# A change to a kernel

A Trainium2 kernel in Tile for eight cores. Each change is traced through the code before it is run; then its result is given, and at the end why.

## The inputs

From the reference program:

~~~python
D_MODEL = 1024
BATCH = 1
SEQ = 256
DEPTH = 2
N_BRANCH = 4
BRANCH_WIDTH = D_MODEL // 4
EPS = 1e-6
CONV_CH = BRANCH_WIDTH
CONV_K = 31
GLA_HEADS = 4
GLA_DV = BRANCH_WIDTH // GLA_HEADS
GLA_DK = GLA_DV // 2
GLA_RANK = 16
GLA_TAU = 16.0
GLA_CHUNK = 64
ATT_HEADS = 4
ATT_KV_HEADS = 2
ATT_HD = BRANCH_WIDTH // ATT_HEADS
ATT_GROUP = ATT_HEADS // ATT_KV_HEADS
WINDOW = 128
ATT_BLOCK = 128
ROPE_THETA = 500000.0
ROPE_DIM = ATT_HD // 4
POOL_WIDTHS = (2, 4, 8, 16)
POOL_GROUP = BRANCH_WIDTH // len(POOL_WIDTHS)
D_FF = 4 * D_MODEL
IN_SPLITS = (
    2 * CONV_CH,
    GLA_HEADS * GLA_DK,
    GLA_HEADS * GLA_DK,
    GLA_HEADS * GLA_DV,
    GLA_HEADS * GLA_DV,
    2 * GLA_RANK,
    ATT_HEADS * ATT_HD,
    ATT_KV_HEADS * ATT_HD,
    ATT_KV_HEADS * ATT_HD,
    len(POOL_WIDTHS) * POOL_GROUP,
    N_BRANCH * D_MODEL,
)
D_IN = int(sum(IN_SPLITS))
IN_OFFSETS = [int(o) for o in np.cumsum(IN_SPLITS)[:-1]]
_first_inputs = setup_float32
~~~

The reference program's inputs, by name, type and shape, before any split over the cores:

~~~text
x: bfloat16 [1, 256, 1024]
norm_mix_g: bfloat16 [2, 1024]
w_in: bfloat16 [2, 1024, 6176]
conv_w: bfloat16 [2, 31, 256]
conv_b: bfloat16 [2, 256]
conv_ln_g: bfloat16 [2, 256]
conv_ln_b: bfloat16 [2, 256]
gla_w_up: bfloat16 [2, 2, 16, 128]
gla_b_up: bfloat16 [2, 2, 128]
gla_norm_g: bfloat16 [2, 256]
attn_sink: bfloat16 [2, 4]
pool_w: bfloat16 [2, 4, 64, 64]
pool_scale: bfloat16 [2, 256]
w_branch: bfloat16 [2, 4, 256, 1024]
w_out: bfloat16 [2, 1024, 1024]
norm_ffn_g: bfloat16 [2, 1024]
w_ffn_up: bfloat16 [2, 1024, 4096]
w_ffn_down: bfloat16 [2, 4096, 1024]
final_norm_g: bfloat16 [1024]
~~~

## The kernel

This version passes the check below. Parts that the changes do not touch are left out, as marked.

~~~python
import numpy as np
import ml_dtypes
import concourse.bass as bass
from concourse import mybir
from concourse.dve_ops import TENSOR_MUL_SAT
BF = mybir.dt.bfloat16
F32 = mybir.dt.float32
ACT = mybir.ActivationFunctionType
ALU = mybir.AluOpType
AX = mybir.AxisListType
L = 2
T = 256
# ... lines 13 to 15 left out
GCLAMP = 2.0 ** 57
# ... lines 17 to 25 left out
def _bf(a):
    return np.ascontiguousarray(np.asarray(a, dtype=np.float32).astype(ml_dtypes.bfloat16))
def _tables():
    t = np.arange(T)
    ident = np.eye(128, dtype=np.float32)
    U = np.zeros((2, 128, 2, 4, T), np.float32)
    SM = np.zeros((2, 128, 2, 2, 128), np.float32)
    AM = np.zeros((2, 128, T), np.float32)
    for half in range(2):
        for ch in range(2):
            s = half * 128 + ch * 64
            fwd = (t[:, None] <= t[None, :]).astype(np.float32)
            uf = fwd - fwd[:, s + 31][:, None]
            uf[:, s + 64:] = 0
            bwd = (t[:, None] >= t[None, :]).astype(np.float32)
            ub = bwd - bwd[:, s + 32][:, None]
            ub[:, :s] = 0
            for d, u in ((0, uf), (1, ub)):
                U[half, :, :, d * 2 + ch, :] = u.reshape(2, 128, T).transpose(1, 0, 2)
        i = half * 128 + np.arange(128)
        mf = (t[:, None] <= i[None, :]).astype(np.float32)
        mb = (t[:, None] >= i[None, :]).astype(np.float32)
        SM[half, :, 0, :, :] = mf.reshape(2, 128, 128).transpose(1, 0, 2)
        SM[half, :, 1, :, :] = mb.reshape(2, 128, 128).transpose(1, 0, 2)
        AM[half] = np.where(np.abs(i[:, None] - t[None, :]) <= 128, 0.0, -1e30)
    BAND = np.zeros((4, 128, 2, T), np.float32)
    for g, w in enumerate((2, 4, 8, 16)):
        lo = np.clip(t - w // 2, 0, T)
        hi = np.clip(t + w // 2, 0, T)
        b = ((t[:, None] >= lo[None, :]) & (t[:, None] < hi[None, :])) / (hi - lo)[None, :]
        b = b - np.eye(T)
        BAND[g] = b.reshape(2, 128, T).transpose(1, 0, 2)
    inv = 1.0 / (500000.0 ** (np.arange(0, 16, 2, dtype=np.float32) / 16))
    ang = t.astype(np.float32)[:, None] * inv[None, :].astype(np.float32)
    cos, sin = np.cos(ang).T, np.sin(ang).T
    RC = np.ones((128, T), np.float32)
    RS = np.zeros((128, T), np.float32)
    RC[64:72], RC[72:80] = cos, cos
    RS[64:72], RS[72:80] = -sin, sin
    PM = np.zeros((128, 64), np.float32)
    for i in range(8):
        PM[64 + i + 8, i] = 1.0
        PM[64 + i, i + 8] = 1.0
    REPK = np.zeros((128, 128), np.float32)
    REPQ = np.zeros((128, 2, 128), np.float32)
    for g in range(4):
        for d in range(32):
            REPK[32 + d, g * 32 + d] = 1.0
            REPQ[d, g % 2, g * 32 + d] = 1.0
    DEL = np.zeros((128, 32), np.float32)
    for p in range(128):
        DEL[p, p % 32] = 1.0
    ROPE = np.stack([RC, RS], 1)
    hm0 = (np.arange(128) % 32 < 16).astype(np.float32)
    HMASK = np.stack([hm0, 1 - hm0], 1)
    ROPEH = np.stack([np.concatenate([ROPE, ROPE[:, :, h * 128:h * 128 + 128]], 2) for h in range(2)], 0)
    CEN = np.zeros((128, 2, 2, 128), np.float32)
    for a in range(2):
# ... lines 84 to 90 stand in the diff
def kernel(tc, ins, outs):
    nc = tc.nc
    nc_ = nc
    V, S, G, PE, SP = nc.vector, nc.scalar, nc.gpsimd, nc.tensor, nc.sync
    tab = {k: nc.inline_tensor(v, name="tab_" + k) for k, v in _tables().items()}
    pid = nc.partition_id()
    head = pid // 2
    half = pid % 2
    kvh = pid // 4
    out = outs[0]
    with (
        tc.sbuf_pool(name="cst", bufs=1) as cst,
# ... lines 103 to 105 left out
        tc.psum_pool(name="ps", bufs=8) as pp,
    ):
        def ps(name):
            return pp.tile([128, 512], F32, name=name, tag="ps")
        gb = {}
        for l in range(L):
            gb["cv", l] = ap.tile([128, 2, T], BF, name=f"g_cv{l}")
            gb["pl", l] = ap.tile([128, 2, T], BF, name=f"g_pl{l}")
            gb["at", l] = ap.tile([128, 4, 128], BF, name=f"g_at{l}")
            gb["gl", l] = ap.tile([128, 4, 128], BF, name=f"g_gl{l}")
            gb["mg", l] = ap.tile([128, 8, T], BF, name=f"g_mg{l}")
# ... lines 117 to 121 left out
        S.preload_act_table_set("natural_log_exp_and_others")
        x0 = cst.tile([128, 2, 1024], BF, name="x0")
        idt = cst.tile([128, 128], BF, name="idt")
        ident = idt[:]
        SP.dma_start(out=idt[:], in_=tab["SMALL"][:, 0:128])
        SP.dma_start(out=x0[:, 0, :], in_=ins["x"][0, 0:128, :])
        S.dma_start(out=x0[:, 1, :], in_=ins["x"][0, 128:256, :])
        gcol = cst.tile([128, 8], BF, name="gcol")
        S.dma_start(out=gcol[:], in_=ins["norm_mix_g"][0].rearrange("(k p) -> p k", p=128))
        small = cst.tile([128, 610 + 2 * T], BF, name="small")
        S.dma_start(out=small[:, 128:610 + 2 * T], in_=tab["SMALL"][:, 128:610 + 2 * T])
        PM = small[:, 128:192]
        REPK = small[:, 192:320]
        REPQ = small[:, 320:576].rearrange("p (c n) -> p c n", c=2)
        DEL = small[:, 576:608]
        HM = small[:, 608:610]
        CEN = small[:, 610:610 + 2 * T].rearrange("p (c d n) -> p c d n", c=2, d=2)
        W = {}
        wA, wG = [], []
        for l in range(L):
            t = wts.tile([128, 8, 640], BF, name=f"wA{l}")
            V.memset(t[:, :, 128:160], 0.0)
            V.memset(t[:, :, 256:288], 0.0)
            wA.append(t)
            wG.append(wts.tile([128, 8, 4, 128], BF, name=f"wG{l}"))
        def pair(t, c0, stride, n):
            return t[:, :, c0:c0 + 2 * stride].rearrange("p k (a s) -> p k a s", a=2)[:, :, :, 0:n]
        def win_dmas(l, eng):
            w = ins["w_in"][l].rearrange("(k p) n -> p k n", p=128)
            def src(off, stride, n):
                return w[:, :, bass.ds(off, n)], w[:, :, bass.ds(off + stride, n)]
            def ld(dst, off, n):
                eng.dma_start(out=dst, in_=w[:, :, bass.ds(off, n)])
            t = wA[l]
            ld(t[:, :, 0:32], 256 + 32 * pid, 32)
            eng.dma_start(out=t[:, :, 64:96], in_=w[:, :, 1280:1312])
            ld(t[:, :, 32:64], 640 + 32 * head, 32)
            ld(t[:, :, 96:128], 32 * pid, 32)
            ld(t[:, :, 160:224], 1568 + 64 * kvh, 64)
            ld(t[:, :, 224:256], 512 + 32 * head, 32)
            ld(t[:, :, 288:352], 1312 + 64 * head, 64)
            ld(t[:, :, 352:416], 768 + 64 * head, 64)
            ld(t[:, :, 416:480], 1696 + 64 * kvh, 64)
            ld(t[:, :, 480:544], 1824 + 64 * head, 64)
            ld(t[:, :, 544:608], 1024 + 64 * head, 64)
        def gate_dmas(l, eng):
            w = ins["w_in"][l].rearrange("(k p) n -> p k n", p=128)
            for n in (0, 3, 2, 1):
                eng.dma_start(out=wG[l][:, :, n, :], in_=w[:, :, bass.ds(2080 + 1024 * n + 128 * pid, 128)])
        wup = wts.tile([128, L, 64], BF, name="wup")
        wupt = wts.tile([128, L, 32], BF, name="wupt")
        sk = wts.tile([128, L], BF, name="sk")
        gng = wts.tile([128, L, 64], BF, name="gng")
        pw = wts.tile([64, L, 32], BF, name="pw")
        pc_ = wts.tile([32, 2 * L], BF, name="pcv")
        cwb = wts.tile([128, L, 256], BF, name="cwb")
        lng = wts.tile([128, 2, L, 2], BF, name="lng")
# ... lines 179 to 190 stand in the diff
            i = ins
            for g in range(4):
                n = 256 if g < 3 else 224
                eng.dma_start(out=cwb[32 * g:32 * g + 32, :, 0:n], in_=i["conv_w"][:, 8 * g:8 * g + n // 32, :].rearrange("l m c -> l (m c)").partition_broadcast(32))
            for d in range(2):
                eng.dma_start(out=wup[64 + 16 * d:80 + 16 * d, :, d * 32:d * 32 + 32], in_=i["gla_w_up"][:, d, :, bass.ds(32 * head, 32)].rearrange("l r k -> r l k"))
            eng.dma_start(out=wup[96:97, :, :].rearrange("o l (d k) -> o l d k", d=2), in_=i["gla_b_up"][:, :, bass.ds(32 * head, 32)].unsqueeze(0))
            eng.dma_start(out=pc_[:, 0:L], in_=i["conv_b"].rearrange("l c -> c l"))
            eng.dma_start(out=sk[:], in_=i["attn_sink"][:, bass.ds(head, 1)].rearrange("l o -> (l o)").partition_broadcast(128))
            eng.dma_start(out=BD[:].rearrange("p a b -> p (a b)"), in_=tab["BAND"][bass.ds(head, 1)].rearrange("o p n -> p (o n)"))
            eng.dma_start(out=pw[:].unsqueeze(1), in_=i["pool_w"][:, bass.ds(head, 1), :, bass.ds(32 * half, 32)].rearrange("l o c d -> c o l d"))
            eng.dma_start(out=pc_[:, L:2 * L], in_=i["pool_scale"][:, bass.ds(64 * head + 32 * half, 32)].rearrange("l c -> c l"))
            eng.dma_start(out=gng[:], in_=i["gla_norm_g"][:, bass.ds(64 * head, 64)].partition_broadcast(128))
            eng.dma_start(out=lng[:, 0], in_=i["conv_ln_g"].rearrange("l (p j) -> p l j", j=2))
            eng.dma_start(out=lng[:, 1], in_=i["conv_ln_b"].rearrange("l (p j) -> p l j", j=2))
            eng.dma_start(out=gn[:, 0:L], in_=i["norm_ffn_g"][:, bass.ds(128 * pid, 128)].rearrange("l c -> c l"))
# ... lines 207 to 213 stand in the diff
                V.tensor_tensor(out=D[:, l], in0=cwb[:, l, :].rearrange("p (m c) -> p m c", m=8), in1=DEL.unsqueeze(1).to_broadcast([128, 8, 32]), op=ALU.mult)
        def prep_fs():
            V.tensor_scalar(out=fs[:, 0:2], in0=sk[:], scalar1=-1.0, scalar2=0.0, op0=ALU.mult, op1=ALU.add)
            V.tensor_copy(fs[:, 2:4], sk[:])
            V.tensor_copy(fs[0:32, 6:8], pc_[:, 0:L])
        def prep_fs2():
            V.tensor_copy(fs[0:32, 4:6], pc_[:, L:2 * L])
            V.tensor_copy(fs[:, 8:16], lng[:].rearrange("p a l j -> p (a l j)"))
            V.tensor_copy(fs[:, 16:20], gn[:])
        Y0, Yp, BW, wo, wu, wd = [], [], [], [], [], []
        for l in range(L):
            Y0.append(wts.tile([128, 2, 2, 128], BF, name=f"Y0{l}"))
# ... lines 226 to 230 left out
        def branch_dmas(l, eng):
            wb = ins["w_branch"][l]
            eng.dma_start(out=Y0[l][:].rearrange("p n j d -> p n (j d)"), in_=wb[0:4:3].rearrange("n (p j) d -> p n (j d)", j=2))
            for p0 in range(0, 128, 16):
                hh = p0 // 32
                eng.dma_start(out=Yp[l][p0:p0 + 16].rearrange("p n j d -> p n (j d)"), in_=wb[1:3, 64 * hh:64 * hh + 64, :].rearrange("n (p j) d -> p n (j d)", j=4))
        def branch_prep(l, e):
            for a in range(2):
                for n in range(2):
                    e.tensor_scalar(out=BW[l][:, n, a].rearrange("p j d -> p (j d)"), in0=Yp[l][:, n].rearrange("p j d -> p (j d)"), scalar1=hm[:, a:a + 1], scalar2=None, op0=ALU.mult)
        def ffn_dmas(l, eng):
            eng.dma_start(out=wo[l][:], in_=ins["w_out"][l].rearrange("(k p) n -> p k n", p=128))
            eng.dma_start(out=wu[l][:], in_=ins["w_ffn_up"][l].rearrange("(k p) n -> p k n", p=128))
            eng.dma_start(out=wd[l][:], in_=ins["w_ffn_down"][l].rearrange("(k p) n -> p k n", p=128))
        hm = cst.tile([128, 2], F32, name="hm")
        win_dmas(0, SP)
        ht_dmas(S)
        small_dmas(G)
# ... lines 249 to 258 stand in the diff
        V.memset(onesm[:], 1.0 / 256)
        P1 = []
        UB = []
        for l in range(L):
            t = ap.tile([128, T], BF, name=f"P1_{l}")
            V.memset(t[96:128, :], 0.0)
            V.memset(t[96:97, :], 1.0)
            P1.append(t)
            u = ap.tile([128, 264], BF, name=f"UB{l}")
            UB.append(u)
            u0 = ap.tile([32, 296], BF, name=f"U0{l}")
            V.memset(u0[:], 0.0)
            UB.append(u0)
        def rsq(out_t, in_ap, scale, power, name):
            sh = list(in_ap.shape)
            lt = wk.tile(sh, F32, name=name + "_ln", tag=f"ln{sh[0]}_{sh[1]}")
            S.activation(out=lt[:], in_=in_ap, func=ACT.Ln, scale=scale, bias=EPS)
            S.activation(out=out_t, in_=lt[:], func=ACT.Exp, scale=power)
        def sigm(out_ap, in_ap, name, scale=-1.0, bias=0.0):
            sh = list(in_ap.shape)
            n = int(np.prod(sh[1:]))
            e = wk.tile([sh[0], n], F32, name=name + "_e", tag=f"sg{sh[0]}_{n}")
# ... lines 281 to 286 stand in the diff
            for _ in range(n):
                PE.matmul(w[:, 0:c], lhsT=ident, rhs=src, start=True, stop=True)
        shared = [t[:] for t in gb.values()]
        with tc.collective(replica_groups=RG, shared_outs=shared, sems=len(gb)) as cc:
            sem = {k: s for k, s in zip(gb, cc.sems)}
            def send(key, src, pat, kind="repeat", **sizes):
                kw = {kind: pat}
                if sizes:
                    kw["sizes"] = sizes
                inc = cc.remote_dma_broadcast_einops(gb[key][:], src, remote_sem=sem[key], **kw)
                cc.wait_inc(sem[key], inc, acquire=[gb[key][:]])
            xres = ap.tile([128, T], F32, name="xres0")
            xo = cst.tile([128, 2, 128], BF, name="xo")
            xg = ap.tile([128, 8, T], BF, name="xgT0")
            sscol = ap.tile([128, 2], F32, name="sscol0")
            dgx = ap.tile([128, 2, 128], BF, name="dgx")
            rb_ps = ps("rb0")
            for b in range(2):
                sqj = wk.tile([128, 1024], BF, name="sqj", tag="dpl")
                S.activation(out=sqj[:], in_=x0[:, b, :], func=ACT.Square, accum_out=sscol[:, b:b + 1])
            for q in range(2):
                tp = pp.tile([128, 4, T], BF, name=f"tpx{q}", tag="ps")
                for b in range(2):
                    for k in range(4):
                        PE.transpose(tp[:, k, b * 128:(b + 1) * 128], x0[:, b, (q * 4 + k) * 128:(q * 4 + k + 1) * 128], ident)
                V.tensor_tensor(out=xg[:, q * 4:q * 4 + 4, :], in0=tp[:], in1=gcol[:, q * 4:q * 4 + 4].unsqueeze(2).to_broadcast([128, 4, T]), op=ALU.mult)
            for b in range(2):
                V.tensor_scalar(out=dgx[:, b, :], in0=ident, scalar1=sscol[:, b:b + 1], scalar2=None, op0=ALU.mult)
            for b in range(2):
                PE.matmul(rb_ps[:, b * 128:(b + 1) * 128], lhsT=ones[:], rhs=dgx[:, b, :], start=True, stop=True)
            PE.matmul(rb_ps[:, T:T + 128], lhsT=ones[:], rhs=dgx[:, bass.ds(half, 1), :].rearrange("p o n -> p (o n)"), start=True, stop=True)
            for b in range(2):
                PE.matmul(rb_ps[:, 384 + b:385 + b], lhsT=dgx[:, b, :], rhs=ones[:, 0:1], start=True, stop=True)
            V.tensor_copy(xo[:], x0[:, :, bass.ds(pid * 128, 128)])
            for l in range(L):
                wa, wg = wA[l], wG[l]
                rbt = wk.tile([128, 386], F32, name=f"rbt{l}", tag="rbt")
# ... lines 324 to 339 stand in the diff
                za = wk.tile([128, 128], F32, name=f"za{l}", tag="za")
# ... lines 341 to 444 stand in the diff
                V.tensor_scalar(out=dg[:], in0=ident, scalar1=mx[:, 5:6], scalar2=None, op0=ALU.mult)
# ... lines 446 to 466 stand in the diff
                PE.transpose(yt[0:64, 0:128], yb[:], ident)
# ... lines 468 to 483 stand in the diff
                    for i in range(2):
                        PE.matmul(yc[:, j * T:(j + 1) * T], lhsT=CEN[:, i, j, :], rhs=cv[:, i, :], start=i == 0, stop=i == 1)
                y2 = wk.tile([128, 2, T], BF, name=f"y2{l}", tag="y2")
                S.activation(out=y2[:].rearrange("p a b -> p (a b)"), in_=yc[:], func=ACT.Square)
                pv = ps(f"pv{l}")
                for j in range(2):
# ... lines 490 to 507 stand in the diff
                        for j in range(2):
                            PE.matmul(pb[:, 0:T], lhsT=Y0[l][:, n // 3, j, :], rhs=src[:, j, :], start=j == 0, stop=j == 1)
                    else:
                        src = gb[key, l]
                        for a in range(2):
                            for j in range(4):
                                PE.matmul(pb[:, a * 128:(a + 1) * 128], lhsT=BW[l][:, n - 1, a, j, :], rhs=src[:, j, :], start=j == 0, stop=j == 3)
                    tm = wk.tile([128, T], F32, name=f"tm{l}{n}", tag=f"tm{n}")
                    V.tensor_tensor(out=tm[:], in0=pb[:, 0:T], in1=gt[:, n, :], op=ALU.mult)
                    tms.append(tm)
                    if len(tms) in (2, 3):
                        G.tensor_tensor(out=tms[-1][:], in0=tms[-1][:], in1=tms[-2][:], op=ALU.add)
# ... lines 520 to 526 stand in the diff
                        PE.transpose(tp[:, b * 128:(b + 1) * 128], xo[:, b, :], ident)
                    S.copy(xres[:], tp[:, 0:T])
                def publish(p, xold, xname, gcol_, kx, ks, nm):
                    xog = wk.tile([128, T], F32, name=f"xog{nm}", tag="xog")
                    V.tensor_scalar(out=xog[:], in0=xold[:], scalar1=gcol_, scalar2=None, op0=ALU.mult)
                    xs = wk.tile([128, T], BF, name=f"xs{nm}", tag="xs")
                    V.scalar_tensor_tensor(out=xs[:], in0=p[:, 0:T], scalar=gcol_, in1=xog[:], op0=ALU.mult, op1=ALU.add)
                    send(kx, xs[:], "R p f -> S p R f")
                    xr = ap.tile([128, T], F32, name=xname)
                    V.tensor_tensor(out=xr[:], in0=p[:, 0:T], in1=xold[:], op=ALU.add)
                    sq = wk.tile([128, T], BF, name=f"sq{nm}", tag="sq")
                    S.activation(out=sq[:], in_=xr[:], func=ACT.Square)
                    pq = ps(f"pq{nm}")
                    PE.matmul(pq[0:1, 0:T], lhsT=ones[:, 0:1], rhs=sq[:], start=True, stop=True)
# ... lines 541 to 547 stand in the diff
                for k in range(8):
                    PE.matmul(pw_[:, 0:T], lhsT=wo[l][:, k, :], rhs=mgA[:, k, :], start=k == 0, stop=k == 7)
                xm = publish(pw_, xres, f"xm{l}", fs[:, 16 + l:17 + l], ("xf", l), ("sf", l), f"f{l}")
                xf = gb["xf", l]
                pf = ps(f"pf{l}")
# ... lines 553 to 558 stand in the diff
                    for k in range(8):
                        PE.matmul(pu[:, 0:T], lhsT=wu[l][:, k, m * 128:(m + 1) * 128], rhs=xf[:, k, :], start=k == 0, stop=k == 7)
                    rl = wk.tile([128, T], BF, name=f"rl{l}{m}", tag=f"rl{m % 2}")
                    S.activation(out=rl[:], in_=pu[:, 0:T], func=ACT.Relu)
# ... lines 563 to 570 stand in the diff
                    if pdn[m] is None:
                        pdn[m] = ps(f"pdn{l}{m}")
                    for k in ks:
                        PE.matmul(pdn[m][:, 0:T], lhsT=wd[l][:, k, m * 128:(m + 1) * 128], rhs=a2[:, k, :], start=k == 0, stop=k == 3)
                    if ks[-1] == 3:
                        (S.copy if m % 2 else V.tensor_copy)(dpl[:, m, :], pdn[m][:, 0:T])
                for m in range(3):
# ... lines 578 to 582 left out
                send(("dn", l), dpl[:], "R p S f -> S p R f", kind="rearrange")
                warm(dpl[:, 7, :], 14, f"wdn{l}")
                pr8 = ps(f"pr8{l}")
                dn = gb["dn", l]
                for r in range(8):
                    PE.matmul(pr8[:, 0:T], lhsT=ident, rhs=dn[:, r, :], start=r == 0, stop=r == 7)
                xres = publish(pr8, xm, f"xres{l + 1}", fs[:, 18 + l:19 + l], ("xn", l), ("sn", l), f"n{l}")
                xg = gb["xn", l]
                if l + 1 < L:
                    sn = gb["sn", l]
                    rb_ps = ps(f"rb{l + 1}")
                    PE.matmul(rb_ps[:, 0:T], lhsT=ones[0:8, :], rhs=sn[:], start=True, stop=True)
                    PE.matmul(rb_ps[:, T:384], lhsT=ones[0:8, :], rhs=sn[:, bass.ds(half * 128, 128)], start=True, stop=True)
# ... lines 596 to 598 left out
            pfc = ps("pfc")
# ... lines 600 to 602 left out
            rsq(rfc[:], pfc[:, 0:2], 1.0 / 1024, -0.5, "rf")
            ov = out[0].rearrange("(b p) d -> p b d", p=128)
            for b in range(2):
                ot = pp.tile([128, 1024], BF, name=f"ot{b}", tag="ps")
                for k in range(8):
                    PE.transpose(ot[:, k * 128:(k + 1) * 128], xg[:, k, b * 128:(b + 1) * 128], ident)
                os_ = wk.tile([128, 1024], BF, name=f"os{b}", tag=f"os{b}")
                V.tensor_scalar(out=os_[:, 0:512], in0=ot[:, 0:512], scalar1=rfc[:, b:b + 1], scalar2=None, op0=ALU.mult)
                S.activation(out=os_[:, 512:1024], in_=ot[:, 512:1024], func=ACT.Copy, scale=rfc[:, b:b + 1])
                SP.dma_start(out=ov[:, b, :], in_=os_[:])
~~~

## The check

Each version is built for the chip and then run in the instruction-level simulator with its race detector on. The run must end, and the outputs must be finite and agree with the reference within bounds. A version can fail by a data race, a semaphore race, a deadlock, NaN or inf, wrong values, a read of memory that it has not written, or a refusal by the build. The simulator fills memory that was never written with NaN and refuses most reads of bytes that still belong to an earlier tile. Tile gives a tile its slot at its first write; tiles of one tag take their slots in the order in which the code first writes them, while other ready work may be reordered; a deadlock over slots is found when the kernel is built.

## Change 1, to the kernel above

~~~diff
--- before.py
+++ after.py
@@ -84,7 +84,8 @@
         for b in range(2):
             CEN[:, a, b, :] = (np.eye(128) if a == b else 0) - 1.0 / 256
     return dict(
-        HT=_bf(np.concatenate([U.reshape(2, 128, 2048), SM.reshape(2, 128, 512), AM, ROPEH.reshape(2, 128, 768)], 2)),
+        HT=_bf(np.concatenate([U.reshape(2, 128, 2048), SM.reshape(2, 128, 512), AM], 2)),
+        RP=_bf(ROPEH.reshape(2, 128, 768)[:, 64:80]),
         BAND=_bf(BAND).reshape(4, 128, 2 * T),
         SMALL=_bf(np.concatenate([ident, PM, REPK, REPQ.reshape(128, 256), DEL, HMASK, CEN.reshape(128, 512)], 1)),
     )
@@ -179,12 +180,14 @@
         gn = wts.tile([128, 2 * L], BF, name="gn")
         fs = wts.tile([128, 32], F32, name="fs")
         D = wts.tile([128, L, 8, 32], BF, name="D")
-        HT = cst.tile([128, 2048 + 512 + 256 + 768], BF, name="HT")
+        HT = cst.tile([128, 2048 + 512 + 256], BF, name="HT")
+        RH = cst.tile([128, 2, 384], BF, name="RH")
+        V.memset(RH[64:128, 0, :], 1.0)
+        V.memset(RH[64:128, 1, :], 0.0)
         BD = cst.tile([128, 2, T], BF, name="BD")
         U = HT[:, 0:2048].rearrange("p (a b c) -> p a b c", a=2, b=4)
         SM = HT[:, 2048:2560]
         AM = HT[:, 2560:2816]
-        RH = HT[:, 2816:3584].rearrange("p (a b) -> p a b", a=2)
         V.memset(wup[:], 0.0)
         V.memset(cwb[96:128, :, 224:256], 0.0)
         def small_dmas(eng):
@@ -207,7 +210,8 @@
             eng.dma_start(out=gn[:, L:L + 1], in_=i["norm_mix_g"][1, bass.ds(128 * pid, 128)].unsqueeze(1))
             eng.dma_start(out=gn[:, L + 1:L + 2], in_=i["final_norm_g"][bass.ds(128 * pid, 128)].unsqueeze(1))
         def ht_dmas(eng):
-            for a, b in ((2816, 3584), (0, 2048), (2048, 2816)):
+            eng.dma_start(out=RH[64:80].rearrange("p c n -> p (c n)"), in_=tab["RP"][bass.ds(half, 1)].rearrange("o p n -> p (o n)"))
+            for a, b in ((0, 2048), (2048, 2816)):
                 eng.dma_start(out=HT[:, a:b], in_=tab["HT"][bass.ds(half, 1), :, a:b].rearrange("o p n -> p (o n)"))
         def prep_D():
             for l in range(L):
@@ -249,10 +253,6 @@
         gate_dmas(0, SP)
         branch_dmas(0, SP)
         ffn_dmas(0, SP)
-        win_dmas(1, SP)
-        gate_dmas(1, SP)
-        branch_dmas(1, SP)
-        ffn_dmas(1, SP)
         ones = cst.tile([128, 128], BF, name="ones")
         V.memset(ones[:], 1.0)
         onesm = cst.tile([128, 128], BF, name="onesm")
@@ -281,6 +281,8 @@
             S.activation(out=e[:], in_=in_ap, func=ACT.Exp, scale=scale, bias=bias)
             S.activation(out=e[:], in_=e[:], func=ACT.Ln, bias=1.0)
             S.activation(out=out_ap, in_=e[:], func=ACT.Exp, scale=-1.0)
+        def touch(dst, src):
+            V.tensor_copy(dst, src)
         def warm(src, n, name):
             w = ps(name)
             c = src.shape[1]
@@ -324,16 +326,23 @@
                 rsq(rbt[:], rb_ps[:, 0:386], 1.0 / 1024, -0.5, f"rb{l}")
                 rbc = rbt[:, 0:T]
                 rcol = rbt[:, 384:386]
+                if l == 1:
+                    touch(wG[1][0:1, 0, 0, 0:1], rbt[0:1, 0:1])
+                    gate_dmas(1, SP)
                 p1 = ps(f"p1_{l}")
                 for k in range(8):
                     PE.matmul(p1[0:96, 0:T], lhsT=wa[:, k, 0:96], rhs=xg[:, k, :], start=k == 0, stop=k == 7)
                 P1s = P1[l]
                 V.tensor_tensor(out=P1s[0:96, :], in0=p1[0:96, 0:T], in1=rbc[0:96, :], op=ALU.mult)
+                cs = wk.tile([32, T], BF, name=f"cs{l}", tag="cs")
+                V.tensor_scalar(out=cs[:], in0=P1s[0:32, :], scalar1=-44.0, scalar2=None, op0=ALU.max)
                 p2 = ps(f"p2_{l}")
                 for k in range(8):
                     PE.matmul(p2[:, 0:T], lhsT=wa[:, k, 96:224], rhs=xg[:, k, :], start=k == 0, stop=k == 7)
-                for k in range(8):
-                    PE.matmul(p2[:, T:384], lhsT=wa[:, k, 224:352], rhs=xg[:, k, bass.ds(half * 128, 128)], start=k == 0, stop=k == 7)
+                sg = wk.tile([32, T], BF, name=f"csg{l}", tag="csg")
+                sigm(sg[:], cs[:], f"cs{l}")
+                P2s = wk.tile([128, 384], BF, name=f"P2s{l}", tag="P2s")
+                V.tensor_tensor(out=P2s[:, 0:T], in0=p2[:, 0:T], in1=rbc, op=ALU.mult)
                 pz = ps(f"pz{l}")
                 for b in range(2):
                     PE.matmul(pz[:, b * 64:(b + 1) * 64], lhsT=P1s[64:128, b * 128:(b + 1) * 128], rhs=wup[64:128, l, :], start=True, stop=True)
@@ -341,104 +350,91 @@
                 S.activation(out=za[:], in_=pz[:, 0:128], func=ACT.Abs)
                 S.activation(out=za[:], in_=za[:], func=ACT.Exp, scale=-1.0)
                 S.activation(out=za[:], in_=za[:], func=ACT.Ln, bias=1.0)
-                cs = wk.tile([32, T], BF, name=f"cs{l}", tag="cs")
-                V.tensor_scalar(out=cs[:], in0=P1s[0:32, :], scalar1=-44.0, scalar2=None, op0=ALU.max)
-                P2s = wk.tile([128, 384], BF, name=f"P2s{l}", tag="P2s")
-                V.tensor_tensor(out=P2s[:], in0=p2[:, 0:384], in1=rbt[:, 0:384], op=ALU.mult)
                 zn = wk.tile([128, 128], F32, name=f"zn{l}", tag="zn")
                 V.tensor_scalar(out=zn[:], in0=pz[:, 0:128], scalar1=-1.0, scalar2=0.0, op0=ALU.mult, op1=ALU.max)
-                sg = wk.tile([32, T], BF, name=f"csg{l}", tag="csg")
-                sigm(sg[:], cs[:], f"cs{l}")
+                for k in range(8):
+                    PE.matmul(p2[:, T:384], lhsT=wa[:, k, 224:352], rhs=xg[:, k, bass.ds(half * 128, 128)], start=k == 0, stop=k == 7)
+                V.tensor_tensor(out=P2s[:, T:384], in0=p2[:, T:384], in1=rbt[:, T:384], op=ALU.mult)
+                u0, ub = UB[2 * l + 1], UB[2 * l]
+                V.tensor_tensor(out=u0[:, 15:15 + T], in0=P2s[0:32, 0:T], in1=sg[:], op=ALU.mult)
+                psu = ps(f"psu{l}")
+                for g in range(4):
+                    PE.matmul(psu[32 * g:32 * g + 32, 0:264], lhsT=ident[0:32, 0:32], rhs=u0[:, 8 * g:8 * g + 264], start=True, stop=True)
                 lg = wk.tile([128, 2, 64], BF, name=f"lg{l}", tag="lg")
                 V.tensor_tensor(out=lg[:].rearrange("p b n -> p (b n)"), in0=za[:], in1=zn[:], op=ALU.add)
-                gt = wk.tile([128, 4, T], BF, name=f"gt{l}", tag="gt")
-                gs = wk.tile([128, 4, T], BF, name=f"gs{l}", tag="gs")
-                def gate_mm(n):
-                    pg = ps(f"pg{l}_{n}")
-                    for k in range(8):
-                        PE.matmul(pg[:, 0:T], lhsT=wg[:, k, n, :], rhs=xg[:, k, :], start=k == 0, stop=k == 7)
-                    V.custom_op(TENSOR_MUL_SAT, out=gs[:, n, :], in0=pg[:, 0:T], in1=rbc, s0=3e38, s1=-44.0)
-                def gate_sg(a):
-                    sigm(gt[:, a:a + 2, :].rearrange("p n t -> p (n t)"), gs[:, a:a + 2, :].rearrange("p n t -> p (n t)"), f"gt{l}{a}")
-                pn = ps(f"pn{l}")
-                vS = wk.tile([128, 2, 192], BF, name=f"vS{l}", tag="vS")
-                for b in range(2):
-                    for k in range(8):
-                        PE.matmul(pn[:, b * 192:(b + 1) * 192], lhsT=xg[:, k, b * 128:(b + 1) * 128], rhs=wa[:, k, 352:544], start=k == 0, stop=k == 7)
-                pr = ps(f"pr{l}")
-                for k in range(8):
-                    PE.matmul(pr[:, 0:64], lhsT=xg[:, k, bass.ds(half * 128, 128)], rhs=wa[:, k, 544:608], start=k == 0, stop=k == 7)
+                pD = ps(f"pD{l}")
+                for g in range(4):
+                    for b in range(2):
+                        PE.matmul(pD[32 * g:32 * g + 32, 0:T], lhsT=lg[:, b, (g // 2) * 32:(g // 2) * 32 + 32], rhs=U[:, b, g, :], start=b == 0, stop=b == 1)
                 if l == 0:
                     prep_D()
                     prep_fs()
+                V.tensor_copy(ub[:], psu[:, 0:264])
+                pk = ps(f"pk{l}")
+                PE.matmul(pk[:, 0:T], lhsT=REPK[32:64, :], rhs=P1s[32:64, :], start=True, stop=True)
+                for c in range(2):
+                    PE.matmul(pk[:, T + c * 64:T + c * 64 + 64], lhsT=REPQ[0:32, c, :], rhs=P2s[0:32, T + c * 64:T + c * 64 + 64], start=True, stop=True)
+                Ek = wk.tile([128, T], F32, name=f"Ek{l}", tag="Ek")
+                S.activation(out=Ek[:], in_=pD[:, 0:T], func=ACT.Exp, scale=1.0 / 16)
+                Eq = wk.tile([128, 128], F32, name=f"Eq{l}", tag="Eq")
+                S.activation(out=Eq[:], in_=pD[:, bass.ds(half * 128, 128)], func=ACT.Exp, scale=-1.0 / 16, bias=float(-0.5 * np.log(32.0)))
+                pc = ps(f"pc{l}")
+                for m in range(8):
+                    PE.matmul(pc[0:32, 0:T], lhsT=D[:, l, m, :], rhs=ub[:, m:m + T], start=m == 0, stop=m == 7)
                 kq0 = wk.tile([128, 384], BF, name=f"kq0{l}", tag="kq0")
                 V.tensor_tensor(out=kq0[64:128, :], in0=P2s[64:128, :], in1=RH[64:128, 0, :], op=ALU.mult)
                 pa = ps(f"pa{l}")
                 PE.matmul(pa[64:128, 0:384], lhsT=PM[64:128, :], rhs=P2s[64:128, :], start=True, stop=True)
                 kq1 = wk.tile([128, 384], BF, name=f"kq1{l}", tag="kq1")
                 V.tensor_tensor(out=kq1[64:128, :], in0=pa[64:128, 0:384], in1=RH[64:128, 1, :], op=ALU.mult)
-                pD = ps(f"pD{l}")
-                for g in range(4):
-                    for b in range(2):
-                        PE.matmul(pD[32 * g:32 * g + 32, 0:T], lhsT=lg[:, b, (g // 2) * 32:(g // 2) * 32 + 32], rhs=U[:, b, g, :], start=b == 0, stop=b == 1)
-                pk = ps(f"pk{l}")
-                PE.matmul(pk[:, 0:T], lhsT=REPK[32:64, :], rhs=P1s[32:64, :], start=True, stop=True)
-                pq_ = ps(f"pqd{l}")
-                for c in range(2):
-                    PE.matmul(pq_[:, c * 64:c * 64 + 64], lhsT=REPQ[0:32, c, :], rhs=P2s[0:32, T + c * 64:T + c * 64 + 64], start=True, stop=True)
-                Ek = wk.tile([128, T], F32, name=f"Ek{l}", tag="Ek")
-                S.activation(out=Ek[:], in_=pD[:, 0:T], func=ACT.Exp, scale=1.0 / 16)
-                Eq = wk.tile([128, 128], F32, name=f"Eq{l}", tag="Eq")
-                S.activation(out=Eq[:], in_=pD[:, bass.ds(half * 128, 128)], func=ACT.Exp, scale=-1.0 / 16, bias=float(-0.5 * np.log(32.0)))
-                u0, ub = UB[2 * l + 1], UB[2 * l]
-                V.tensor_tensor(out=u0[:, 15:15 + T], in0=P2s[0:32, 0:T], in1=sg[:], op=ALU.mult)
-                psu = ps(f"psu{l}")
-                for g in range(4):
-                    PE.matmul(psu[32 * g:32 * g + 32, 0:264], lhsT=ident[0:32, 0:32], rhs=u0[:, 8 * g:8 * g + 264], start=True, stop=True)
-                V.tensor_copy(ub[:], psu[:, 0:264])
-                gate_mm(0)
-                pc = ps(f"pc{l}")
-                for m in range(8):
-                    PE.matmul(pc[0:32, 0:T], lhsT=D[:, l, m, :], rhs=ub[:, m:m + T], start=m == 0, stop=m == 7)
+                cpl = wk.tile([32, T], BF, name=f"cpl{l}", tag="cpl")
+                S.activation(out=cpl[:], in_=pc[0:32, 0:T], func=ACT.Identity, bias=fs[0:32, 6 + l:7 + l])
+                send(("cv", l), cpl[:], "R (p j) f -> S (R p) j f", j=2)
+                if l == 1:
+                    touch(Y0[1][0:1, 0, 0, 0:1], cpl[0:1, 0:1])
+                    branch_dmas(1, SP)
+                    ffn_dmas(1, SP)
                 pS = ps(f"pS{l}")
                 PE.matmul(pS[:, 0:T], lhsT=ident, rhs=AM[:], start=True, stop=False)
                 for i, (a, b) in enumerate(((kq0, kq0), (kq0, kq1), (kq1, kq0), (kq1, kq1))):
                     PE.matmul(pS[:, 0:T], lhsT=a[64:128, T:384], rhs=b[64:128, 0:T], start=False, stop=i == 3)
-                gate_mm(1)
-                for b in range(2):
-                    V.tensor_scalar(out=vS[:, b, :], in0=pn[:, b * 192:(b + 1) * 192], scalar1=rcol[:, b:b + 1], scalar2=None, op0=ALU.mult)
-                cpl = wk.tile([32, T], BF, name=f"cpl{l}", tag="cpl")
-                S.activation(out=cpl[:], in_=pc[0:32, 0:T], func=ACT.Identity, bias=fs[0:32, 6 + l:7 + l])
-                send(("cv", l), cpl[:], "R (p j) f -> S (R p) j f", j=2)
-                mx = wk.tile([128, 8], F32, name=f"mx{l}", tag="mx")
-                V.reduce_max(mx[:, 0:1], pS[:, 0:T], axis=AX.X)
-                V.tensor_scalar(out=mx[:, 1:2], in0=mx[:, 0:1], scalar1=-0.125, scalar2=fs[:, l:l + 1], op0=ALU.mult, op1=ALU.min)
                 kd = wk.tile([128, T], BF, name=f"kd{l}", tag="kd")
                 V.scalar_tensor_tensor(out=kd[:], in0=Ek[:], scalar=GCLAMP, in1=pk[:, 0:T], op0=ALU.min, op1=ALU.mult)
                 qd = wk.tile([128, 128], BF, name=f"qd{l}", tag="qd")
-                V.scalar_tensor_tensor(out=qd[:], in0=Eq[:], scalar=GCLAMP, in1=pq_[:, 0:128], op0=ALU.min, op1=ALU.mult)
-                pe = wk.tile([128, T], BF, name=f"pe{l}", tag="pe")
-                S.activation(out=pe[:], in_=pS[:, 0:T], func=ACT.Exp, scale=0.125, bias=mx[:, 1:2], accum_out=mx[:, 2:3])
-                S.activation(out=mx[:, 3:4], in_=mx[:, 1:2], func=ACT.Exp, bias=fs[:, 2 + l:3 + l])
+                V.scalar_tensor_tensor(out=qd[:], in0=Eq[:], scalar=GCLAMP, in1=pk[:, T:384], op0=ALU.min, op1=ALU.mult)
                 gM = wk.tile([128, 2, 2, 128], BF, name=f"gM{l}", tag="gM")
                 for d in range(2):
                     gS = ps(f"gS{l}{d}")
                     for b in range(2):
                         PE.matmul(gS[:, b * 128:b * 128 + 128], lhsT=kd[64 * d:64 * d + 64, b * 128:(b + 1) * 128], rhs=qd[64 * d:64 * d + 64, :], start=True, stop=True)
                     V.tensor_tensor(out=gM[:, d].rearrange("p a c -> p (a c)"), in0=gS[:, 0:T], in1=SM[:, d * T:(d + 1) * T], op=ALU.mult)
-                if l == 0:
-                    prep_fs2()
-                    V.tensor_copy(hm[:], HM)
-                    branch_prep(0, V)
-                pd = ps(f"pd{l}")
+                pn = ps(f"pn{l}")
+                vS = wk.tile([128, 2, 192], BF, name=f"vS{l}", tag="vS")
                 for b in range(2):
-                    PE.matmul(pd[0:64, 0:T], lhsT=vS[:, b, 128:192], rhs=BD[:, b, :], start=b == 0, stop=b == 1)
-                dS = wk.tile([64, T], BF, name=f"dS{l}", tag="dS")
-                S.copy(dS[:], pd[0:64, 0:T])
-                py = ps(f"py{l}")
-                PE.matmul(py[0:32, 0:T], lhsT=pw[:, l, :], rhs=dS[:], start=True, stop=True)
-                gate_sg(0)
-                gate_mm(2)
+                    for k in range(8):
+                        PE.matmul(pn[:, b * 192:(b + 1) * 192], lhsT=xg[:, k, b * 128:(b + 1) * 128], rhs=wa[:, k, 352:544], start=k == 0, stop=k == 7)
+                for k in range(8):
+                    PE.matmul(pn[:, 384:448], lhsT=xg[:, k, bass.ds(half * 128, 128)], rhs=wa[:, k, 544:608], start=k == 0, stop=k == 7)
+                mx = wk.tile([128, 8], F32, name=f"mx{l}", tag="mx")
+                V.reduce_max(mx[:, 0:1], pS[:, 0:T], axis=AX.X)
+                V.tensor_scalar(out=mx[:, 1:2], in0=mx[:, 0:1], scalar1=-0.125, scalar2=fs[:, l:l + 1], op0=ALU.mult, op1=ALU.min)
+                pe = wk.tile([128, T], BF, name=f"pe{l}", tag="pe")
+                S.activation(out=pe[:], in_=pS[:, 0:T], func=ACT.Exp, scale=0.125, bias=mx[:, 1:2], accum_out=mx[:, 2:3])
+                S.activation(out=mx[:, 3:4], in_=mx[:, 1:2], func=ACT.Exp, bias=fs[:, 2 + l:3 + l])
+                for b in range(2):
+                    V.tensor_scalar(out=vS[:, b, :], in0=pn[:, b * 192:(b + 1) * 192], scalar1=rcol[:, b:b + 1], scalar2=None, op0=ALU.mult)
+                go = ps(f"go{l}")
+                for i, (b, d) in enumerate(((0, 0), (0, 1), (1, 0), (1, 1))):
+                    PE.matmul(go[:, 0:64], lhsT=gM[:, d, b, :], rhs=vS[:, b, 0:64], start=i == 0, stop=i == 3)
+                grs = wk.tile([128, 64], F32, name=f"grs{l}", tag="grs")
+                V.tensor_scalar(out=grs[:], in0=pn[:, 384:448], scalar1=rbt[:, bass.ds(half + 384, 1)], scalar2=-44.0, op0=ALU.mult, op1=ALU.max)
+                gsg = wk.tile([128, 64], F32, name=f"gsg{l}", tag="gsg")
+                sigm(gsg[:], grs[:], f"gr{l}")
+                G.tensor_tensor(out=grs[:], in0=grs[:], in1=gng[:, l, :], op=ALU.mult)
+                G.tensor_tensor(out=gsg[:], in0=gsg[:], in1=grs[:], op=ALU.mult)
+                oj = wk.tile([128, 64], F32, name=f"oj{l}", tag="oj")
+                S.activation(out=oj[:], in_=go[:, 0:64], func=ACT.Square, accum_out=mx[:, 6:7])
+                rsq(mx[:, 7:8], mx[:, 6:7], 1.0 / 64, -0.5, f"go{l}")
                 V.tensor_tensor(out=mx[:, 4:5], in0=mx[:, 2:3], in1=mx[:, 3:4], op=ALU.add)
                 V.reciprocal(mx[:, 5:6], mx[:, 4:5])
                 dg = wk.tile([128, 128], BF, name=f"dg{l}", tag="dg")
@@ -446,21 +442,6 @@
                 pT = ps(f"pT{l}")
                 for b in range(2):
                     PE.matmul(pT[:, b * 128:(b + 1) * 128], lhsT=pe[:, b * 128:(b + 1) * 128], rhs=dg[:], start=True, stop=True)
-                pTs = wk.tile([128, 2, 128], BF, name=f"pTs{l}", tag="pTs")
-                V.tensor_copy(pTs[:].rearrange("p b n -> p (b n)"), pT[:, 0:T])
-                go = ps(f"go{l}")
-                for i, (b, d) in enumerate(((0, 0), (0, 1), (1, 0), (1, 1))):
-                    PE.matmul(go[:, 0:64], lhsT=gM[:, d, b, :], rhs=vS[:, b, 0:64], start=i == 0, stop=i == 3)
-                grs = wk.tile([128, 64], F32, name=f"grs{l}", tag="grs")
-                V.tensor_scalar(out=grs[:], in0=pr[:, 0:64], scalar1=rbt[:, bass.ds(half + 384, 1)], scalar2=-44.0, op0=ALU.mult, op1=ALU.max)
-                oj = wk.tile([128, 64], F32, name=f"oj{l}", tag="oj")
-                S.activation(out=oj[:], in_=go[:, 0:64], func=ACT.Square, accum_out=mx[:, 6:7])
-                rsq(mx[:, 7:8], mx[:, 6:7], 1.0 / 64, -0.5, f"go{l}")
-                gsg = wk.tile([128, 64], F32, name=f"gsg{l}", tag="gsg")
-                sigm(gsg[:], grs[:], f"gr{l}")
-                G.tensor_tensor(out=grs[:], in0=grs[:], in1=gng[:, l, :], op=ALU.mult)
-                G.tensor_tensor(out=gsg[:], in0=gsg[:], in1=grs[:], op=ALU.mult)
-                gate_mm(3)
                 yb = wk.tile([128, 64], BF, name=f"yb{l}", tag="yb")
                 V.scalar_tensor_tensor(out=yb[:], in0=go[:, 0:64], scalar=mx[:, 7:8], in1=gsg[:], op0=ALU.mult, op1=ALU.mult)
                 yt = pp.tile([128, 1024], BF, name=f"yt{l}", tag="ps")
@@ -468,16 +449,14 @@
                 gpl = wk.tile([64, 128], BF, name=f"gpl{l}", tag="gpl")
                 V.tensor_copy(gpl[:], yt[0:64, 0:128])
                 send(("gl", l), gpl[:], "R (p j) f -> S (R p) j f", j=4)
+                pTs = wk.tile([128, 2, 128], BF, name=f"pTs{l}", tag="pTs")
+                V.tensor_copy(pTs[:].rearrange("p b n -> p (b n)"), pT[:, 0:T])
                 po = ps(f"po{l}")
                 for b in range(2):
                     PE.matmul(po[0:64, 0:128], lhsT=vS[:, b, 64:128], rhs=pTs[:, b, :], start=b == 0, stop=b == 1)
                 apl = wk.tile([64, 128], BF, name=f"apl{l}", tag="apl")
                 V.tensor_copy(apl[:], po[0:64, 0:128])
                 send(("at", l), apl[:], "R (p j) f -> S (R p) j f", j=4)
-                ppl = wk.tile([32, T], BF, name=f"ppl{l}", tag="ppl")
-                V.tensor_scalar(out=ppl[:], in0=py[0:32, 0:T], scalar1=fs[0:32, 4 + l:5 + l], scalar2=None, op0=ALU.mult)
-                send(("pl", l), ppl[:], "R (p j) f -> S (R p) j f", j=2)
-                gate_sg(2)
                 cv = gb["cv", l]
                 yc = ps(f"yc{l}")
                 for j in range(2):
@@ -490,18 +469,44 @@
                     PE.matmul(pv[:, 0:T], lhsT=onesm[:], rhs=y2[:, j, :], start=j == 0, stop=j == 1)
                 rs = wk.tile([128, T], F32, name=f"rs{l}", tag="rs")
                 rsq(rs[:], pv[:, 0:T], 1.0, -0.5, f"rs{l}")
+                if l == 0:
+                    prep_fs2()
                 yt_ = wk.tile([128, 2, T], BF, name=f"yt_{l}", tag="yt_")
                 V.tensor_tensor(out=yt_[:], in0=yc[:].rearrange("p (j t) -> p j t", j=2), in1=rs[:].unsqueeze(1).to_broadcast([128, 2, T]), op=ALU.mult)
+                ym = wk.tile([128, 2, T], BF, name=f"ym{l}", tag="ym")
                 for j in range(2):
                     V.tensor_scalar(out=yt_[:, j, :], in0=yt_[:, j, :], scalar1=fs[:, 8 + 2 * l + j:9 + 2 * l + j], scalar2=fs[:, 12 + 2 * l + j:13 + 2 * l + j], op0=ALU.mult, op1=ALU.add)
-                ym = wk.tile([128, 2, T], BF, name=f"ym{l}", tag="ym")
                 V.tensor_scalar(out=ym[:], in0=yt_[:], scalar1=-44.0, scalar2=None, op0=ALU.max)
                 sy = wk.tile([128, 2, T], BF, name=f"sy{l}", tag="sy")
                 sigm(sy[:].rearrange("p a b -> p (a b)"), ym[:].rearrange("p a b -> p (a b)"), f"sy{l}")
                 ya = wk.tile([128, 2, T], BF, name=f"ya{l}", tag="ya")
                 V.tensor_tensor(out=ya[:], in0=yt_[:], in1=sy[:], op=ALU.mult)
+                pd = ps(f"pd{l}")
+                for b in range(2):
+                    PE.matmul(pd[0:64, 0:T], lhsT=vS[:, b, 128:192], rhs=BD[:, b, :], start=b == 0, stop=b == 1)
+                dS = wk.tile([64, T], BF, name=f"dS{l}", tag="dS")
+                V.tensor_copy(dS[:], pd[0:64, 0:T])
+                py = ps(f"py{l}")
+                PE.matmul(py[0:32, 0:T], lhsT=pw[:, l, :], rhs=dS[:], start=True, stop=True)
+                ppl = wk.tile([32, T], BF, name=f"ppl{l}", tag="ppl")
+                V.tensor_scalar(out=ppl[:], in0=py[0:32, 0:T], scalar1=fs[0:32, 4 + l:5 + l], scalar2=None, op0=ALU.mult)
+                send(("pl", l), ppl[:], "R (p j) f -> S (R p) j f", j=2)
+                gt = wk.tile([128, 4, T], BF, name=f"gt{l}", tag="gt")
+                gs = wk.tile([128, 4, T], BF, name=f"gs{l}", tag="gs")
+                for a in (0, 2):
+                    for n in (a, a + 1):
+                        pg = ps(f"pg{l}_{n}")
+                        for k in range(8):
+                            PE.matmul(pg[:, 0:T], lhsT=wg[:, k, n, :], rhs=xg[:, k, :], start=k == 0, stop=k == 7)
+                        V.custom_op(TENSOR_MUL_SAT, out=gs[:, n, :], in0=pg[:, 0:T], in1=rbc, s0=3e38, s1=-44.0)
+                    sigm(gt[:, a:a + 2, :].rearrange("p n t -> p (n t)"), gs[:, a:a + 2, :].rearrange("p n t -> p (n t)"), f"gt{l}{a}")
+                if l == 0:
+                    V.tensor_copy(hm[:], HM)
+                    branch_prep(0, V)
+                if l == 1:
+                    branch_prep(1, V)
                 tms = []
-                for n, key in ((2, "at"), (1, "gl"), (3, "pl"), (0, "cv")):
+                for n, key in ((3, "pl"), (0, "cv"), (2, "at"), (1, "gl")):
                     pb = ps(f"pb{l}_{n}")
                     if n in (0, 3):
                         src = ya if n == 0 else gb[key, l]
@@ -520,7 +525,7 @@
                 mg = wk.tile([128, T], BF, name=f"mg{l}", tag="mg")
                 V.tensor_tensor(out=mg[:], in0=tms[-1][:], in1=tms[-2][:], op=ALU.add)
                 send(("mg", l), mg[:], "R p f -> S p R f")
-                warm(mg[:], 14, f"wmg{l}")
+                warm(mg[:], 9, f"wmg{l}")
                 if l == 0:
                     tp = pp.tile([128, 1024], BF, name="tpo", tag="ps")
                     for b in range(2):
@@ -541,7 +546,7 @@
                     sr = wk.tile([1, T], BF, name=f"sr{nm}", tag="sr")
                     S.copy(sr[:], pq[0:1, 0:T])
                     send(ks, sr[:], "R p f -> S (R p) f")
-                    warm(xs[:], 12, f"wm{nm}")
+                    warm(xs[:], 9, f"wm{nm}")
                     return xr
                 mgA = gb["mg", l]
                 pw_ = ps(f"pwo{l}")
@@ -553,6 +558,9 @@
                 PE.matmul(pf[:, 0:T], lhsT=ones[0:8, :], rhs=gb["sf", l][:], start=True, stop=True)
                 rr = wk.tile([128, T], F32, name=f"rr{l}", tag="rr")
                 rsq(rr[:], pf[:, 0:T], 1.0 / 1024, -1.0, f"rr{l}")
+                if l == 0:
+                    touch(wA[1][0:1, 0, 0:1], rr[0:1, 0:1])
+                    win_dmas(1, SP)
                 a2 = wk.tile([128, 4, T], BF, name=f"a2{l}", tag="a2")
                 for m in range(4):
                     pu = ps(f"pu{l}{m}")
@@ -563,8 +571,6 @@
                     r2 = wk.tile([128, T], BF, name=f"r2{l}{m}", tag=f"r2{m % 2}")
                     V.scalar_tensor_tensor(out=r2[:], in0=pu[:, 0:T], scalar=0.0, in1=rr[:], op0=ALU.max, op1=ALU.mult)
                     V.tensor_tensor(out=a2[:, m, :], in0=rl[:], in1=r2[:], op=ALU.mult)
-                if l == 0:
-                    branch_prep(1, V)
                 dpl = wk.tile([128, 8, T], BF, name=f"dpl{l}", tag="dpl")
                 pdn = [None] * 8
                 def down(m, ks):
~~~

### Trace

1. Hunks in order.
 - `_tables`: `HT` loses ROPEH; a new table `RP` holds rows 64:80.
 - Tiles: `HT` is 2816 wide; `RH` is a new tile [128, 2, 384] with two memsets.
 - `ht_dmas`: one DMA into `RH[64:80]`, two into `HT`.
 - Layer-1 weight DMAs leave the start; `touch` is new.
 - Layer head: gate DMAs at l == 1, `p2` and `P2s` split in two, `cs`/`sg` earlier.
 - Branch body reordered: `pq_` goes into `pk[:, T:384]`, `pr` into `pn[:, 384:448]`, gates last, branch and FFN DMAs at l == 1.
 - Tail: `pTs` moved, `prep_fs2` and `branch_prep` moved, `dS` copied by Vector, merge order 3, 0, 2, 1.
 - `warm` counts 9; `win_dmas(1, SP)` after `rr`.

2. Rope table. `ROPEH.reshape(2, 128, 768)[:, 64:80]` is [2, 16, 768], laid out as c × 384. `RH[64:80].rearrange("p c n -> p (c n)")` is [16, 768]. Are rows 80:128 right? The old table had RC = 1 and RS = 0 outside 64:80; the memsets put 1.0 in c = 0 and 0.0 in c = 1 over rows 64:128. They are traced before `ht_dmas(S)`, so Tile orders the overlapping writes. Readers use only `RH[64:128, ...]`, so rows 0:64 stay unread. `HT` has 2048 + 512 + 256 = 2816 columns, covered by (0, 2048) and (2048, 2816). The SBUF trade is 1536 bytes out, 1536 in.

3. Late weights. `touch(wA[1][0:1, 0, 0:1], rr[0:1, 0:1])` writes one element; `ld(t[:, :, 0:32], ...)` overwrites it later, a tracked write after write. Columns 0:608 of `wA[1]` are covered by the loads and the memsets at 128:160 and 256:288. The first reader is `p1` at l = 1, traced later. `touch(wG[1][0:1, 0, 0, 0:1], ...)` is covered by the n = 0 gate DMA; the readers, `pg1_n`, come later. `Y0[1]`'s element is covered by the full `Y0` load. `Yp[1]` is filled by eight 16-row DMAs before `branch_prep(1, V)` reads it, and `wo[1]`, `wu[1]`, `wd[1]` are read further down. None of the three touches depends on the data it precedes, so no cycle arises.

4. Scalars. `prep_fs` writes `fs[:, 0:4]` and `fs[0:32, 6:8]` before `cpl` and `mx[:, 1:2]` read them. `prep_fs2` writes 4:6, 8:16 and 16:20 ahead of the `yt_` scaling, `ppl` and `publish`. `hm` is copied just before `branch_prep(0, V)` and is still live at l = 1. `prep_D` precedes `pc`. Each moved read has its writer above it.

5. `p2` in two groups. The group on `p2[:, 0:T]` ends, Vector reads it into `P2s[:, 0:T]`, then the group on `p2[:, T:384]` opens with start. By the Trainium skill's PSUM page that start clears bits, not data, and the first group adds nothing more. Vector against PE in this bank is serialized by Tile's bank tracker. `P2s[:, T:384]` is written before `kq0`, `pa` and the REPQ matmuls read it.

6. `pn`. Three groups at 0:192, 192:384 and 384:448 take 448 of 512 fp32 columns. All contract 128 partitions, so they occupy every row group, and PE completes them in order. `grs` reads `pn[:, 384:448]`, which matches `pr`'s 64 columns.

7. `pk`. The old code gave these products two PSUM tiles, `pk` and `pq_`. Now:
 `PE.matmul(pk[:, 0:T], lhsT=REPK[32:64, :], rhs=P1s[32:64, :], ...)`
 `PE.matmul(pk[:, T + c * 64:T + c * 64 + 64], lhsT=REPQ[0:32, c, :], rhs=P2s[0:32, ...], ...)`
 Columns are 0:256, then 256:320 (c = 0) and 320:384 (c = 1): disjoint, 1536 bytes, one bank. The outputs span partitions 0:128, all four quadrants. Can the writes meet? The first operand starts at partition 32 with K = 32, hence row tile 32; the next two start at partition 0, row tile 0. These are different row groups of the array.

8. Does anything order them? The Trainium skill's TensorE page says matmuls on different row groups run concurrently, starting about 4 ns apart, and start and finish in program order. The first streams 256 columns, over 100 ns even warm, so the 64-column matmul behind it would write the same bank × quadrants meanwhile. Might a wait on Vector separate them? `P2s[:, T:384]` is computed before `u0`, and the `psu` matmuls, earlier on PE, already depend on `u0`, a later Vector instruction. Nothing fresh therefore needs awaiting between the pair. No full-array matmul stands between them in the text either; the three are adjacent.

9. Does Tile close it? It serializes two engines on one bank, but two TensorE instructions get queue order only, which is insufficient across row tiles. The Trainium skill's PSUM page says different row tiles must not access one bank at the same time, that software has to order them, and that a violation raises `PSUM_COLLISION`. The columns being disjoint does not help, since the conflict is per bank × quadrant. No printed line gives an ordering. Finding: an unordered bank conflict in `pk`, in both layers on every core.

10. Do other shared banks have the same shape? `psu` uses operands at rows 0:32 for all four column tiles: one row tile. `pz` uses 64:128 twice. `gS` is a separate tile per d, so rows 0:64 and 64:128 have their own banks. `pS` mixes a K = 128 matmul with K = 64 ones on 64:128; the full one overlaps their row groups, and the rest share one row tile. `pD` contracts 128. Only `pk` joins disjoint row groups.

11. PSUM slots, eight of tag `ps`. First writes run rb, p1, p2, pz, psu, pD, pk, pc, then pa takes rb's slot (released by `rbt`), pS p1's, gS0 and gS1 those of p2 and pz, pn psu's, go pD's. `pk` is released by `kd` and `qd`, both before gS0's readers. Later yc stays through `yt_`, with pv, pd and py behind it. Every release precedes the demand, so no slot cycle appears.

12. Sends and the remainder. Orders become cv, gl, at, pl on every core alike, each with its own semaphore, so a wait cannot be met by another key's increments. The merge reads each `gb` tile after its `send`. `Y0[l][:, n // 3, ...]` and `BW[l][:, n - 1, ...]` still follow n, and the sum does not depend on order beyond rounding. `dS` on Vector reads PSUM legally. Fewer `warm` matmuls change no result. `u0` takes `P2s[0:32]` and `sg`, both starting in quadrant 0; `kq0` has both inputs at partition 64.

13. Weighing. Tables, weights, scalars, slots and semaphores close on printed lines. What remains is step 9: two row tiles writing the bank of `pk` with only queue order between them, where the preceding code kept two banks. The pair is adjacent with no intervening wait, so it should be met in layer 0. The expected first failure is a PSUM bank conflict; the residual doubt is whether the simulator lets these two matmuls overlap.

Verdict before the run: it fails with a data race (chance of passing: 27 in 100).

### Result

The version failed with a data race.

~~~text
concourse.bass_interp.WorkerRaceCondition: Worker process crashed during simulation: 1 (exit code 1), 2 (exit code 1), 3 (exit code 1), 4 (exit code 1), 5 (exit code 1), 6 (exit code 1), 7 (exit code 1), 8 (exit code 1)
Worker 1 raised bass_rust.PsumBankConflict: PSUM bank conflict (core 0): PE WRITE(pk0_363) and the earlier PE WRITE(pk0_363) both use PSUM bank 0, partitions 0-31, and nothing orders them: the earlier instruction is PE instruction #120 and engine PE is only synchronized with PE instructions through #94. PSUM collision: two Tensor Engine matmuls from different row tiles (stationary operands at SBUF partitions 32 and 0, tiling mode 32x128) write the same PSUM bank quadrant (partitions 0-127 and 0-127) without ordering. The PE array runs different row tiles of one tiling mode concurrently; on trn [cut]
Prior Instruction I-364 :  PE Matmult out=[dt.float32@pk0_363_set:[[512, 128], [1, 256]]] in=[dt.bfloat16@P1_0_237_set+8192:[[256, 32], [1, 256]], dt.bfloat16@small_144_set+36096:[[1122, 32], [1, 128]]] start_tensor_calc=True stop_tensor_calc=True tile_size=(32, 128) tile_position=(32, 0) ldweights=False  layer=timed_kernel
Current Instruction I-365 :  PE Matmult out=[dt.float32@pk0_363_set+256:[[512, 128], [1, 64]]] in=[dt.bfloat16@P2s0_320_set+256:[[384, 32], [1, 64]], dt.bfloat16@small_144_set+320:[[1122, 32], [1, 128]]] start_tensor_calc=True stop_tensor_calc=True tile_size=(32, 128) tile_position=(0, 0) ldweights=False  layer=timed_kernel
Prior Instruction Traceback:
File "kernel.py", line 374, in kernel
PE.matmul(pk[:, 0:T], lhsT=REPK[32:64, :], rhs=P1s[32:64, :], start=True, stop=True)
~~~

## Trying a fix

Step 9 found this fault: instructions I-364 and I-365 are the REPK and first REPQ matmuls, with stationary operands at partitions 32 and 0, both writing `pk0_363` in bank 0. PE #120 is beyond the synchronized #94. The message is cut after "on trn". A repair needs a separate bank for the REPQ products.

~~~diff
--- before.py
+++ after.py
@@ -373,6 +373,7 @@
                 pk = ps(f"pk{l}")
                 PE.matmul(pk[:, 0:T], lhsT=REPK[32:64, :], rhs=P1s[32:64, :], start=True, stop=True)
+                pq_ = ps(f"pqd{l}")
                 for c in range(2):
-                    PE.matmul(pk[:, T + c * 64:T + c * 64 + 64], lhsT=REPQ[0:32, c, :], rhs=P2s[0:32, T + c * 64:T + c * 64 + 64], start=True, stop=True)
+                    PE.matmul(pq_[:, c * 64:c * 64 + 64], lhsT=REPQ[0:32, c, :], rhs=P2s[0:32, T + c * 64:T + c * 64 + 64], start=True, stop=True)
                 Ek = wk.tile([128, T], F32, name=f"Ek{l}", tag="Ek")
                 S.activation(out=Ek[:], in_=pD[:, 0:T], func=ACT.Exp, scale=1.0 / 16)
@@ -402,5 +403,5 @@
                 V.scalar_tensor_tensor(out=kd[:], in0=Ek[:], scalar=GCLAMP, in1=pk[:, 0:T], op0=ALU.min, op1=ALU.mult)
                 qd = wk.tile([128, 128], BF, name=f"qd{l}", tag="qd")
-                V.scalar_tensor_tensor(out=qd[:], in0=Eq[:], scalar=GCLAMP, in1=pk[:, T:384], op0=ALU.min, op1=ALU.mult)
+                V.scalar_tensor_tensor(out=qd[:], in0=Eq[:], scalar=GCLAMP, in1=pq_[:, 0:128], op0=ALU.min, op1=ALU.mult)
                 gM = wk.tile([128, 2, 2, 128], BF, name=f"gM{l}", tag="gM")
                 for d in range(2):
~~~

`pk` and `pq_` are live together, so they hold different banks and the two row tiles no longer meet. `qd` reads the same 128 columns. One more `ps` tile per layer shifts the slots, but `kd` and `qd` release both before the `gS` products need reading, and no slot cycle is seen among the eight. The remaining risk is a second fault in the late weight loads or in left-out lines, which the early stop would have hidden. Chance of passing: 84 in 100.

The patched version passed the check.

The run confirms that separate banks for `pk` and `pq_` end the reported conflict, and that the rest of the change passes with them; the patched version was not run on a chip. The try's sentence that a repair needs a separate bank is too strict: a real ordering between the two products would also end the conflict. The patch cures the fault and adds no wait between the two products. It gives up only the change's sharing of one PSUM tile, so each layer first-writes one more `ps` tile. No second fault was hidden.

## Why change 1 failed

The deciding rule is in the Trainium skill's PSUM page: different row tiles must not write one bank and quadrant at the same time, and software has to order them. Queue order does not. Before the change, `pk` and `pq_` were two live PSUM tiles, which never share a bank, so the overlap of the two products was harmless. On a chip the page measured this kind of pairing as error 1004 at four or more fp32 columns per matmul.

The trace in hindsight. Steps 7 to 9 decided it and hold. The run settles step 13's doubt: the detector reports the two matmuls because nothing orders them.

Step 11's conclusion stands: a deadlock over slots is found when the kernel is built, and the failing version was built and reached the simulation; the patched version, with one more tile per layer, shows no slot cycle either. Its list of first writes is incomplete for layer 0, where `tpx0` and `tpx1` are written before rb, so in the failing version pk and pc follow them into their slots.

Step 5 leaned on Tile's tracker, which covers two engines.

To carry over. When matmul outputs from separate PSUM tiles are merged into one bank, compare the start partitions and the row counts of their stationary operands: different row tiles of one tiling mode on the same quadrants need separate banks or a real ordering, however disjoint the columns.
